# A change to a kernel

A Trainium2 kernel in Tile. Each change is traced through the code before it is run; then its result is given, and at the end why.

## The inputs

From the reference program:

~~~python
D_MODEL = 1024
BATCH = 1
SEQ = 256
DEPTH = 1
HEAD_DIM = 64
N_HEADS_MOBA = 8
N_HEADS_SB = 8
D_MOBA = N_HEADS_MOBA * HEAD_DIM
D_SB = N_HEADS_SB * HEAD_DIM
MOBA_BLOCK = 256
MOBA_TOP_K = 3
Q_CHUNK = 128
ROPE_THETA = 500000.0
ROPE_DIM = HEAD_DIM // 4
D_FF = 2816
FFN_RES = 0.5
EPS = 1e-6
D_IN = 3 * D_MOBA + 3 * D_SB + 2 * D_MODEL
NEG = -1e30
kernel_name = "hybrid_moba_stickbreaking_macaron"
_drawn_inputs = setup_inputs
def setup_inputs(seed: int = 0) -> dict:
    key = jax.random.key(seed)
    ks = jax.random.split(key, 18)
    def w(k, shape, fan_in):
        return jax.random.normal(k, shape, jnp.float32) * fan_in ** -0.5
    def gain(k):
        return 1.0 + 0.05 * jax.random.normal(k, (DEPTH, D_MODEL), jnp.float32)
    return {
        "x": jax.random.normal(ks[0], (BATCH, SEQ, D_MODEL), jnp.float32),
        "positions": jnp.broadcast_to(jnp.arange(SEQ, dtype=jnp.int32), (BATCH, SEQ)),
        "ffn1_norm": gain(ks[1]),
        "ffn1_w_gate": w(ks[2], (DEPTH, D_MODEL, D_FF), D_MODEL),
        "ffn1_w_up": w(ks[3], (DEPTH, D_MODEL, D_FF), D_MODEL),
        "ffn1_w_down": w(ks[4], (DEPTH, D_FF, D_MODEL), D_FF),
        "mix_norm": gain(ks[5]),
        "w_in": w(ks[6], (DEPTH, D_MODEL, D_IN), D_MODEL),
        "b_gate": 0.02 * jax.random.normal(ks[7], (DEPTH, 2 * D_MODEL), jnp.float32),
        "w_branch_moba": w(ks[8], (DEPTH, D_MOBA, D_MODEL), D_MOBA),
        "w_branch_sb": w(ks[9], (DEPTH, D_SB, D_MODEL), D_SB),
        "w_out": w(ks[10], (DEPTH, D_MODEL, D_MODEL), D_MODEL),
        "ffn2_norm": gain(ks[11]),
        "ffn2_w_gate": w(ks[12], (DEPTH, D_MODEL, D_FF), D_MODEL),
        "ffn2_w_up": w(ks[13], (DEPTH, D_MODEL, D_FF), D_MODEL),
        "ffn2_w_down": w(ks[14], (DEPTH, D_FF, D_MODEL), D_FF),
        "final_norm": 1.0 + 0.05 * jax.random.normal(ks[15], (D_MODEL,), jnp.float32),
    }
def setup_inputs(seed=0):
    import zlib
    import numpy as np
    out = dict(_drawn_inputs(seed))
    spreads = {}
    factors = {'b_gate': 8.0, 'ffn2_norm': 3.029}
    for name, (base, spread) in spreads.items():
        noise = np.random.default_rng([zlib.crc32(name.encode()), seed]).standard_normal(out[name].shape)
        drawn = base * np.exp(spread * noise) if base else spread * noise
        out[name] = __import__('jax').numpy.asarray(drawn.astype(out[name].dtype))
    for name, factor in factors.items():
        out[name] = (out[name] * factor).astype(out[name].dtype)
    return out
~~~

## The kernel

This version passes the check below.

~~~python
from contextlib import ExitStack
import concourse.bass as bass
import concourse.tile as tile
from concourse import mybir
from concourse.masks import make_identity
from concourse._compat import with_exitstack
F32 = mybir.dt.float32
F32R = mybir.dt.float32r
BF16 = mybir.dt.bfloat16
I32 = mybir.dt.int32
AF = mybir.ActivationFunctionType
ALU = mybir.AluOpType
AX = mybir.AxisListType
PSUM = bass.MemoryType.PSUM
P = 128
T = 256
D = 1024
FF = 2816
KD = D // P
FB = FF // 256
KF = FF // P
HD = 64
NH = 8
EPS = 1e-6
NEG = -1e30
CH = 2
N_TILES = 376
W_IN = FB * KD + 2 * KF
W_BR = W_IN + 10 * KD
W_OUT = W_BR + 16
W_FFN2 = W_OUT + 2 * KD
TAIL = 4
WB = 10
AHEAD = 7
INV_FREQ = [
    float.fromhex(s)
    for s in (
        "0x1.0p+0", "0x1.8d275ep-3", "0x1.34119p-5", "0x1.ddee9cp-8",
        "0x1.72ba44p-10", "0x1.1f91fp-12", "0x1.be2188p-15", "0x1.5a0f4ep-17",
    )
]
def _inv_two_pi_pieces(n):
    from fractions import Fraction
    rest = 1 / Fraction(
        "6.283185307179586476925286766559005768394338798750211641949889184615632812572417997256"
    )
    out = []
    for _ in range(n):
        e = 0
        while rest * Fraction(2) ** e < 2048:
            e += 1
        piece = Fraction(int(rest * Fraction(2) ** e)) / Fraction(2) ** e
        out.append(float(piece))
        rest -= piece
    return out
TURNS = _inv_two_pi_pieces(5)
TWO_PI = 6.2831850
class Weave:
    def __init__(self):
        self.now = 0
        self.tasks = []
    def add(self, gen, delay=0, long=False):
        self.tasks.append([self.now + delay, gen, long])
    def _step(self, task):
        try:
            d = next(task[1])
        except StopIteration:
            self.tasks.remove(task)
            return True
        task[0] = self.now + max(d, 1)
        return d > 0
    def tick(self):
        self.now += 1
        for task in sorted(self.tasks, key=lambda task: task[2]):
            if task[0] <= self.now and self._step(task):
                return
    def flush(self, long=False):
        while any(long or not task[2] for task in self.tasks):
            self.now += 1
            for task in list(self.tasks):
                if long or not task[2]:
                    self._step(task)
class Weights:
    def __init__(self, nc, pool, stream, gain, bufs, ahead):
        self.nc, self.pool, self.stream, self.gain = nc, pool, stream, gain
        self.bufs, self.ahead = bufs, ahead
        self.loaded = self.ready = self.freed = self.at = 0
        self.raw, self.parts = {}, {}
    def load(self, n):
        while self.loaded < min(n, N_TILES // CH):
            c = self.loaded
            raw = self.pool.tile([P, CH * 512], F32, name=f"raw{c}", tag="raw", bufs=3)
            for j in range(CH if c < 4 else 1):
                s = slice(j * 512, (j + 1) * 512) if c < 4 else slice(0, CH * 512)
                self.nc.sync.dma_start(raw[:, s], self.stream[c, :, s])
            self.raw[c] = raw
            self.loaded += 1
    def split(self):
        i = self.ready
        self.load(i // CH + 1)
        raw = self.raw[i // CH][:, i % CH * 512:i % CH * 512 + 512]
        hi = self.pool.tile([P, 512], F32R, name=f"wh{i}", tag="wh", bufs=self.bufs)
        lo = self.pool.tile([P, 512], F32R, name=f"wl{i}", tag="wl", bufs=self.bufs)
        g = self.gain(i)
        if g is None:
            self.nc.scalar.copy(hi, raw)
            self.nc.vector.tensor_sub(lo, raw, hi.bitcast(F32))
        else:
            self.nc.scalar.activation(hi, raw, AF.Copy, scale=g)
            self.nc.vector.scalar_tensor_tensor(lo, raw, g, hi.bitcast(F32), op0=ALU.mult, op1=ALU.subtract)
        self.parts[i] = hi, lo
        self.ready += 1
        if i % CH == CH - 1:
            del self.raw[i // CH]
            self.load(i // CH + 1 + 3)
    def pump(self):
        if self.ready < min(self.freed + self.bufs, self.at + self.ahead, N_TILES):
            self.split()
    def get(self, i):
        self.at = max(self.at, i)
        while self.ready <= i:
            assert self.ready < self.freed + self.bufs
            self.split()
        return self.parts[i]
    def done(self, i):
        assert i == self.freed
        self.freed += 1
        del self.parts[i]
@with_exitstack
def hybrid_layer_kernel(ctx, tc, x, pos, gains, g_final, bgate, wstream, out):
    nc = tc.nc
    ctx.enter_context(tc.manual_schedule())
    consts = ctx.enter_context(tc.tile_pool(name="consts", bufs=1))
    wpool = ctx.enter_context(tc.tile_pool(name="wpool", bufs=1))
    work = ctx.enter_context(tc.tile_pool(name="work", bufs=1))
    psum = ctx.enter_context(tc.tile_pool(name="psum", bufs=1, space=PSUM))
    def acc_bank(nm):
        return psum.tile([P, 512], F32, name=nm, tag="acc", bufs=3)
    def y_bank(nm):
        return psum.tile([P, 512], F32, name=nm, tag="y", bufs=1)
    def two_banks(nm):
        return psum.tile([P, 1024], F32, name=nm, tag="pr", bufs=2)
    def big(nm, dt=F32R):
        return work.tile([P, 1024], dt, name=nm, tag="big", bufs=24)
    def wide(nm, w=768):
        return work.tile([P, w], F32, name=nm, tag="f", bufs=4)
    def wide_r(nm):
        return work.tile([P, 768], F32R, name=nm, tag="r", bufs=4)
    def row512(nm):
        return work.tile([P, 512], F32, name=nm, tag="tok", bufs=4)
    h = [consts.tile([P, D], F32, name=f"h{t}") for t in range(2)]
    gk = consts.tile([P, 3 * KD], F32, name="gk")
    posi = consts.tile([P, 2], I32, name="posi")
    def gain(i):
        for n, (lo, hi) in enumerate(((0, FB * KD), (W_IN, W_BR), (W_FFN2, W_FFN2 + FB * KD))):
            if lo <= i < hi:
                k = n * KD + (i - lo) % KD
                return gk[:, k:k + 1]
        return None
    W = Weights(nc, wpool, wstream, gain, WB, AHEAD)
    def load_x(t, c):
        s = slice(c * 512, c * 512 + 512)
        nc.sync.dma_start(h[t][:, s], x[t * P:(t + 1) * P, s])
    load_x(0, 0)
    nc.sync.dma_start(gk, gains)
    load_x(0, 1)
    W.load(2)
    load_x(1, 0)
    W.load(3)
    load_x(1, 1)
    nc.sync.dma_start(posi, pos)
    nc.scalar.preload_act_table_set("silu_and_others")
    zeros = consts.tile([P, 512], BF16, name="zeros")
    nc.vector.memset(zeros, 0.0)
    ident = consts.tile([P, P], F32, name="ident")
    make_identity(nc, ident)
    identb = consts.tile([P, P], BF16, name="identb")
    nc.gpsimd.tensor_copy(identb, ident)
    mask_a = consts.tile([P, 2, P], BF16, name="mask_a")
    nc.gpsimd.memset(mask_a, 0.0)
    mask_b = consts.tile([P, 2, P], BF16, name="mask_b")
    nc.gpsimd.memset(mask_b, 0.0)
    for j in range(2):
        nc.gpsimd.affine_select(out=mask_a[:, j, :], in_=mask_a[:, j, :], compare_op=ALU.is_ge, fill=NEG,
                                base=0, pattern=[[-1, P]], channel_multiplier=1)
        nc.gpsimd.affine_select(out=mask_b[:, j, :], in_=mask_b[:, j, :], compare_op=ALU.is_gt, fill=NEG,
                                base=0, pattern=[[1, P]], channel_multiplier=-1)
    ones_f = wide("ones_f", 256)
    nc.gpsimd.memset(ones_f, -1.0)
    nc.gpsimd.affine_select(out=ones_f[:, 0:P], in_=ones_f[:, 0:P], compare_op=ALU.is_ge, fill=0.0,
                            base=0, pattern=[[-1, P]], channel_multiplier=1)
    sums = consts.tile([P, 2 * P], F32R, name="sums")
    nc.gpsimd.tensor_copy(sums, ones_f)
    tri, ones = sums[:, 0:P], sums[:, P:2 * P]
    warm = y_bank("warm")
    def keep_warm(n):
        for _ in range(n):
            nc.tensor.matmul(warm, zeros[:, 0:P], zeros, start=True, stop=True)
    weave = Weave()
    def mm3(o, ah, al, w, first, last):
        wh, wl = w
        nc.tensor.matmul(o, ah, wh, start=first, stop=False)
        nc.tensor.matmul(o, ah, wl, start=False, stop=False)
        nc.tensor.matmul(o, al, wh, start=False, stop=last)
    def unit(o, a, w, first, last):
        mm3(o, a[0], a[1], w, first, last)
        weave.tick()
        W.pump()
    def split(dst_h, dst_l, src, hi_engine=None):
        (hi_engine or nc.scalar.copy)(dst_h, src)
        nc.vector.tensor_sub(dst_l, src, dst_h.bitcast(F32))
    def square(t, ms, cols):
        junk = work.tile([P, D], BF16, name=f"sq_{ms.name}", tag="junk", bufs=1)
        nc.scalar.activation(junk[:, cols], h[t][:, cols], AF.Square, scale=1.0 / 32.0, accum_out=ms)
    def inv_rms(t, nm, r):
        v = consts.tile([P, 4], F32, name=f"v_{nm}{t}")
        m, e = v[:, 0:1], v[:, 1:2]
        square(t, m, slice(0, D))
        yield 4
        nc.vector.tensor_scalar(m, m, EPS, None, op0=ALU.add)
        nc.vector.tensor_scalar(r.bitcast(I32), m.bitcast(I32), -0.5, 1597463007.0, op0=ALU.mult, op1=ALU.add)
        for _ in range(3):
            nc.gpsimd.tensor_mul(e, r, r)
            nc.gpsimd.tensor_mul(e, e, m)
            nc.gpsimd.tensor_scalar(e, e, -0.5, 1.5, op0=ALU.mult, op1=ALU.add)
            nc.gpsimd.tensor_mul(r, r, e)
    class Normed:
        def __init__(self, t, nm):
            self.t, self.nm = t, nm
            self.parts = big(f"{nm}h{t}"), big(f"{nm}l{t}")
            self.r = consts.tile([P, 1], F32, name=f"r_{nm}{t}")
            self.tp = two_banks(f"tp_{nm}{t}")
        def half(self, c, src=None):
            s = slice(c * 512, c * 512 + 512)
            src = h[self.t][:, s] if src is None else src
            for k in range(4):
                nc.tensor.transpose(self.tp[:, c * 512 + k * P:c * 512 + (k + 1) * P], src[:, k * P:(k + 1) * P], ident)
            split(self.parts[0][:, s], self.parts[1][:, s], self.tp[:, s])
        def rms(self, delay=0):
            weave.add(inv_rms(self.t, self.nm, self.r), delay)
        def blk(self, k):
            return [q[:, k * P:(k + 1) * P] for q in self.parts]
    def lagged(n, lag):
        for k in range(n + lag):
            if k < n:
                yield 0, k
            if k >= lag:
                yield 1, k - lag
    def ffn(base, xn, nm, on_half, last=False):
        hts = []
        def hidden(b, banks):
            def evac(t):
                sh = wide(f"sh_{nm}{b}_{t}", 512)
                nc.scalar.activation(sh[:, 0:256], banks[t][:, 0:256], AF.Silu, scale=xn[t].r)
                nc.vector.scalar_tensor_tensor(sh[:, 256:512], banks[t][:, 256:512], xn[t].r, sh[:, 0:256],
                                               op0=ALU.mult, op1=ALU.mult)
                return sh
            return evac
        def transpose_hidden(b, shs):
            tp = two_banks(f"htp_{nm}{b}")
            for j in range(2):
                for t in range(2):
                    nc.tensor.transpose(tp[:, j * 256 + t * P:j * 256 + (t + 1) * P],
                                        shs[t][:, 256 + j * P:256 + (j + 1) * P], ident)
            s = slice(b % 2 * 512, b % 2 * 512 + 512)
            split(hts[b // 2][0][:, s], hts[b // 2][1][:, s], tp[:, 0:512])
            return
            yield
        for b in range(FB):
            if b % 2 == 0:
                hts.append((big(f"hth_{nm}{b}"), big(f"htl_{nm}{b}")))
            banks = {}
            evac = hidden(b, banks)
            shs = [None, None]
            for t, k in lagged(KD, KD if b == 0 else 2):
                if k == 0:
                    banks[t] = acc_bank(f"gu_{nm}{b}_{t}")
                i = base + b * KD + k
                unit(banks[t], xn[t].blk(k), W.get(i), k == 0, k == KD - 1)
                if t == 1:
                    W.done(i)
                if k == KD - 1:
                    shs[t] = evac(t)
            weave.add(transpose_hidden(b, shs), 4)
        base += FB * KD
        banks = {}
        def out_bank(t, c):
            if (t, c) not in banks:
                if (t, c) != (1, 1):
                    banks[t, c] = acc_bank(f"dn_{nm}{t}{c}")
                else:
                    banks[t, c] = two_banks(f"dn_{nm}{t}{c}") if last else y_bank(f"dn_{nm}{t}{c}")
            return banks[t, c]
        def down(t, c, k, i, piece=None):
            o = k % 4 * 256 + t * P
            ht = [q[:, o:o + P] for q in hts[k // 4]]
            w = W.get(i)
            bank = out_bank(t, c)
            if (t, c) == (1, 1) and last:
                for j in range(2) if piece is None else (piece,):
                    mm3(bank[:, j * 512:j * 512 + 256], *ht, [q[:, j * 256:j * 256 + 256] for q in w], k == 0, k == KF - 1)
                weave.tick()
                W.pump()
            else:
                unit(bank, ht, w, k == 0, k == KF - 1)
        def residual(t, c, piece=None):
            if piece is None:
                ps, s = banks[t, c][:, 0:512], slice(c * 512, c * 512 + 512)
            else:
                ps = banks[t, c][:, piece * 512:piece * 512 + 256]
                s = slice(c * 512 + piece * 256, c * 512 + piece * 256 + 256)
            nc.vector.scalar_tensor_tensor(h[t][:, s], ps, 0.5, h[t][:, s], op0=ALU.mult, op1=ALU.add)
        head = KF - TAIL
        for k in range(head):
            for c in range(2):
                for t in range(2):
                    down(t, c, k, base + 2 * k + c)
                W.done(base + 2 * k + c)
        weave.flush()
        for t in range(2):
            for c in range(2):
                pieces = (0, 1) if last and (t, c) == (1, 1) else (None,)
                for piece in pieces:
                    for k in range(head, KF):
                        i = base + 2 * head + c * TAIL + k - head
                        down(t, c, k, i, piece)
                        if t == 1 and piece in (None, 1):
                            W.done(i)
                    residual(t, c, piece)
                    on_half(t, c, piece)
    xn = [Normed(t, "x") for t in range(2)]
    keep_warm(7)
    xn[0].half(0)
    W.split()
    xn[0].half(1)
    keep_warm(6)
    W.split()
    xn[0].rms(1)
    def start_t1():
        for c in range(2):
            xn[1].half(c)
            yield 2
        xn[1].rms(1)
    weave.add(start_t1(), 3)
    cos = consts.tile([P, 2, 16], F32, name="cos")
    sin = consts.tile([P, 2, 16], F32, name="sin")
    def rope_tables():
        g = nc.vector
        pf = consts.tile([P, 2], F32, name="pf")
        g.tensor_copy(pf, posi)
        ang = consts.tile([P, 8, 2], F32, name="ang")
        for i in range(8):
            g.tensor_scalar(ang[:, i, :], pf, INV_FREQ[i], None, op0=ALU.mult)
        yield 1
        ang2 = ang.rearrange("p i t -> p (i t)")
        ah = consts.tile([P, 16], F32R, name="ah")
        g.tensor_copy(ah, ang2)
        parts = consts.tile([P, 2, 16], F32, name="aparts")
        yield 1
        g.tensor_copy(parts[:, 0, :], ah.bitcast(F32))
        g.tensor_sub(parts[:, 1, :], ang2, ah.bitcast(F32))
        parts2 = parts.rearrange("p a b -> p (a b)")
        pr = consts.tile([P, 5, 32], F32, name="pr")
        yield 1
        for i, c in enumerate(TURNS):
            g.tensor_scalar(pr[:, i, :], parts2, c, None, op0=ALU.mult)
        pr2 = pr.rearrange("p a b -> p (a b)")
        rnd = consts.tile([P, 160], F32, name="rnd")
        yield 1
        for magic in (1.5 * 2.0 ** 34, 1.5 * 2.0 ** 23):
            g.tensor_scalar(rnd, pr2, magic, -magic, op0=ALU.add, op1=ALU.add)
            yield 1
            g.tensor_sub(pr2, pr2, rnd)
            yield 1
        f = consts.tile([P, 2, 16], F32, name="turns")
        f2 = f.rearrange("p a b -> p (a b)")
        g.tensor_add(f2, pr[:, 4, :], pr[:, 3, :])
        for i in (2, 1, 0):
            yield 1
            g.tensor_add(f2, f2, pr[:, i, :])
        sc = consts.tile([P, 2, 16], F32, name="sc_turns")
        yield 1
        g.tensor_add(sc[:, 0, :], f[:, 1, :], f[:, 0, :])
        yield 1
        g.tensor_scalar(sc[:, 1, :], sc[:, 0, :], 0.25, None, op0=ALU.add)
        sc2 = sc.rearrange("p a b -> p (a b)")
        magic = 1.5 * 2.0 ** 23
        yield 1
        g.tensor_scalar(rnd[:, 0:32], sc2, magic, -magic, op0=ALU.add, op1=ALU.add)
        yield 1
        g.tensor_sub(sc2, sc2, rnd[:, 0:32])
        trig = consts.tile([P, 2, 8, 2], F32, name="trig")
        yield 2
        nc.scalar.activation(trig.rearrange("p a i t -> p (a i t)"), sc2, AF.Sin, scale=TWO_PI)
        yield 2
        for t in range(2):
            for half in range(2):
                s = slice(half * 8, half * 8 + 8)
                g.tensor_copy(cos[:, t, s], trig[:, 1, :, t])
                g.tensor_scalar(sin[:, t, s], trig[:, 0, :, t], 1.0 if half else -1.0, None, op0=ALU.mult)
    weave.add(rope_tables(), 30)
    un = [None, None]
    def next_norm(dst, nm):
        def on_half(t, c, piece=None):
            def go():
                if dst[t] is None:
                    dst[t] = Normed(t, nm)
                dst[t].half(c)
                if c == 1:
                    dst[t].rms(1)
                return
                yield
            weave.add(go(), 2)
        return on_half
    ffn(0, xn, "f1", next_norm(un, "u"))
    nc.scalar.preload_act_table_set("natural_log_exp_and_others")
    rq = [consts.tile([P, 1], F32, name=f"rq{t}") for t in range(2)]
    def project(bi, evac):
        banks = {}
        for t, k in lagged(KD, KD if bi == 0 else 2):
            if k == 0:
                banks[t] = acc_bank(f"in{bi}_{t}")
                if bi == 0 and t == 1:
                    weave.flush()
            i = W_IN + bi * KD + k
            unit(banks[t], un[t].blk(k), W.get(i), k == 0, k == KD - 1)
            if t == 1:
                W.done(i)
            if k == KD - 1:
                evac(t, banks[t])
    def rotate(dst, t):
        d3 = dst.rearrange("p (h d) -> p h d", d=HD)
        t1 = work.tile([P, NH, 16], F32, name=f"t1_{dst.name}", tag="rot1", bufs=2)
        t2 = work.tile([P, NH, 16], F32, name=f"t2_{dst.name}", tag="rot2", bufs=2)
        g = nc.gpsimd
        g.tensor_mul(t1, d3[:, :, 0:16], cos[:, t, :].unsqueeze(1).to_broadcast([P, NH, 16]))
        g.tensor_mul(t2[:, :, 0:8], d3[:, :, 8:16], sin[:, t, 0:8].unsqueeze(1).to_broadcast([P, NH, 8]))
        g.tensor_mul(t2[:, :, 8:16], d3[:, :, 0:8], sin[:, t, 8:16].unsqueeze(1).to_broadcast([P, NH, 8]))
        g.tensor_add(d3[:, :, 0:16], t1, t2)
    def heads(b0, nm, res, rotary, diagonal):
        for j, which in enumerate("qk"):
            src = {}
            def evac(t, ps, j=j, which=which, src=src):
                dst = row512(f"{which}{nm}{t}")
                if j == 0:
                    if nm == "a":
                        nc.gpsimd.tensor_scalar(rq[t], un[t].r, 0.125, None, op0=ALU.mult)
                    nc.scalar.activation(dst, ps, AF.Copy, scale=rq[t])
                else:
                    nc.scalar.activation(dst, ps, AF.Copy, scale=un[t].r)
                if rotary:
                    rotate(dst, t)
                src[t] = dst
            def turn(which=which, src=src):
                tp = two_banks(f"{which}tp{nm}")
                for pr in range(4):
                    for t in range(2):
                        nc.tensor.transpose(tp[:, pr * 256 + t * P:pr * 256 + (t + 1) * P], src[t][:, pr * P:(pr + 1) * P], ident)
                if which != diagonal:
                    parts = big(f"{which}Th{nm}"), big(f"{which}Tl{nm}")
                    for c in range(2):
                        s = slice(c * 512, c * 512 + 512)
                        split(parts[0][:, s], parts[1][:, s], tp[:, s])
                    res[which] = [[q[:, pr * 256:(pr + 1) * 256] for q in parts] for pr in range(4)]
                else:
                    tp4 = tp.rearrange("p (c t) -> p c t", t=256)
                    for c in range(2):
                        for j in range(2):
                            rows = slice(j * HD, j * HD + HD)
                            dst = [q[rows].rearrange("p (c j t) -> p c j t", c=2, j=2)[:, :, j, :] for q in res["bd"][c]]
                            split(dst[0], dst[1], tp4[rows, c * 2:c * 2 + 2, :])
                    res[which] = [[q[:, pr % 2 * 512:pr % 2 * 512 + 512] for q in res["bd"][pr // 2]] for pr in range(4)]
                return
                yield
            if which == diagonal:
                res["bd"] = [(big(f"bdh{nm}{c}"), big(f"bdl{nm}{c}")) for c in range(2)]
                for c in range(2):
                    for q in res["bd"][c]:
                        for half in range(2):
                            q5 = q[half * HD:(half + 1) * HD].rearrange("p (c j t) -> p c j t", c=2, j=2)
                            nc.gpsimd.memset(q5[:, :, 1 - half, :].bitcast(F32), 0.0)
            project(b0 + j, evac)
            weave.add(turn(), 4)
        vs = big(f"vh{nm}"), big(f"vl{nm}")
        def evac_v(t, ps):
            s = slice(t * 512, t * 512 + 512)
            nc.scalar.activation(vs[0][:, s], ps, AF.Copy, scale=un[t].r)
            nc.vector.scalar_tensor_tensor(vs[1][:, s], ps, un[t].r, vs[0][:, s].bitcast(F32),
                                           op0=ALU.mult, op1=ALU.subtract)
            if t == 1:
                res["v"] = [[q[:, s * 512:(s + 1) * 512] for q in vs] for s in range(2)]
        project(b0 + 2, evac_v)
    def pass3(o, a, b, first, last):
        for i, (p, q) in enumerate(((0, 0), (0, 1), (1, 0))):
            nc.tensor.matmul(o, a[p], b[q], start=first and i == 0, stop=last and i == 2, skip_group_check=True)
    def two(ap, w):
        return ap.rearrange("p (j w) -> p j w", w=w)
    def values(pr, v, w0, w1, y, nm):
        ps = y_bank(f"y_{nm}{pr}")
        ps2 = two(ps, 256)
        pc = slice(pr * P, pr * P + P)
        pass3(ps2, [q[:, pc] for q in v[0]], w0, True, False)
        pass3(ps2[:, :, 128:256], [q[:, pc] for q in v[1]], w1, False, True)
        cs = slice(pr * 256, pr * 256 + 256)
        for j in range(2):
            rows = slice(j * HD, j * HD + HD)
            split(y[0][rows, cs], y[1][rows, cs], ps[rows, j * 256:j * 256 + 256])
    def moba_pair(pr, a, y):
        while "q" not in a or "k" not in a:
            yield 0
        q, k = a["q"][pr], a["k"][pr]
        S = two_banks(f"S{pr}")
        pass3(S[:, 0:512], [e[:, 128:256] for e in q], k, True, False)
        nc.tensor.matmul(two(S[:, 0:512], 256)[:, :, 128:256], identb, mask_a, start=False, stop=True, skip_group_check=True)
        pass3(two(S[:, 512:768], 128), [e[:, 0:128] for e in q], [two(e, 256)[:, :, 0:128] for e in k], True, False)
        nc.tensor.matmul(two(S[:, 512:768], 128), identb, mask_a, start=False, stop=True, skip_group_check=True)
        st = consts.tile([P, 12], F32, name=f"st{pr}")
        nc.vector.reduce_max(st[:, 0:2], two(S[:, 0:512], 256), axis=AX.X, negate=True)
        nc.vector.reduce_max(st[:, 2:4], two(S[:, 512:768], 128), axis=AX.X, negate=True)
        p = wide(f"p{pr}")
        pieces = [slice(0, 256), slice(256, 512), slice(512, 640), slice(640, 768)]
        for i, s in enumerate(pieces):
            nc.scalar.activation(p[:, s], S[:, s], AF.Exp, bias=st[:, i:i + 1], accum_out=st[:, 4 + i:5 + i])
        yield 4
        nc.vector.reciprocal(st[:, 8:12], st[:, 4:8])
        for i, s in enumerate(pieces):
            nc.vector.tensor_scalar(p[:, s], p[:, s], st[:, 8 + i:9 + i], None, op0=ALU.mult)
        yield 4
        tp = two_banks(f"ptp{pr}")
        for i, o in enumerate((512, 0, 128, 640, 256, 384)):
            nc.tensor.transpose(tp[:, i * P:(i + 1) * P], p[:, o:o + P], ident)
        ph, pl = wide_r(f"ph{pr}"), wide_r(f"pl{pr}")
        split(ph, pl, tp[:, 0:768])
        yield 4
        while "v" not in a:
            yield 0
        w = [two(e, 384) for e in (ph, pl)]
        values(pr, a["v"], [e[:, :, 0:256] for e in w], [e[:, :, 256:384] for e in w], y, "a")
    def stick_pair(pr, b, y):
        while "q" not in b or "k" not in b:
            yield 0
        q, k = b["q"][pr], b["k"][pr]
        z = two_banks(f"z{pr}")
        z0, z1 = two(z[:, 0:512], 256), two(z[:, 512:768], 128)
        pass3(z[:, 0:512], [e[:, 0:128] for e in k], q, True, False)
        nc.tensor.matmul(z0[:, :, 0:128], identb, mask_b, start=False, stop=False, skip_group_check=True)
        pass3(z1, [e[:, 128:256] for e in k], [two(e, 256)[:, :, 128:256] for e in q], True, False)
        nc.tensor.matmul(z1, identb, mask_b, start=False, stop=False, skip_group_check=True)
        zz = z[:, 0:768]
        e = wide(f"e{pr}")
        nc.scalar.activation(e, zz, AF.Abs)
        nc.scalar.activation(e, e, AF.Exp, scale=-1.0)
        nc.scalar.activation(e, e, AF.Ln, bias=1.0)
        yield 5
        sp = wide(f"sp{pr}")
        nc.vector.scalar_tensor_tensor(sp, zz, 0.0, e, op0=ALU.max, op1=ALU.add)
        sh, sl = wide_r(f"sh{pr}"), wide_r(f"sl{pr}")
        split(sh, sl, sp, nc.vector.tensor_copy)
        yield 4
        for i, s in enumerate((sh, sl)):
            s1 = two(s[:, 512:768], 128)
            nc.tensor.matmul(z[:, 0:512], tri, s[:, 0:512], start=False, stop=False, skip_group_check=True)
            nc.tensor.matmul(z1, tri, s1, start=False, stop=i == 1, skip_group_check=True)
            nc.tensor.matmul(z0[:, :, 128:256], ones, s1, start=False, stop=i == 1, skip_group_check=True)
        w = wide(f"w{pr}")
        nc.scalar.activation(w, zz, AF.Exp)
        yield 4
        wh, wl = wide_r(f"wwh{pr}"), wide_r(f"wwl{pr}")
        split(wh, wl, w, nc.vector.tensor_copy)
        yield 4
        while "v" not in b:
            yield 0
        values(pr, b["v"], [two(e[:, 0:512], 256) for e in (wh, wl)], [two(e[:, 512:768], 128) for e in (wh, wl)], y, "b")
    a, b, ys = {}, {}, {}
    def lane(j):
        for pr in (j, j + 2):
            if "a" not in ys:
                ys["a"] = big("yah"), big("yal")
            yield from moba_pair(pr, a, ys["a"])
            yield 1
        for pr in (j, j + 2):
            if "b" not in ys:
                ys["b"] = big("ybh"), big("ybl")
            yield from stick_pair(pr, b, ys["b"])
            yield 1
    weave.add(lane(0), 36, long=True)
    weave.add(lane(1), 42, long=True)
    heads(0, "a", a, True, "k")
    heads(3, "b", b, False, "q")
    gates = {}
    for gi in range(4):
        bg = work.tile([P, 512], F32, name=f"bg{gi}", tag="bg", bufs=2)
        src = bgate[gi * 512:(gi + 1) * 512]
        nc.gpsimd.dma_start(bg, bass.AP(tensor=src.tensor, offset=src.offset, ap=[[0, P], [1, 512]]))
        def evac_g(t, ps, gi=gi, bg=bg):
            if gi % 2 == 0:
                gates[gi // 2, t] = big(f"gate{gi}_{t}", F32)
            g = gates[gi // 2, t][:, gi % 2 * 512:gi % 2 * 512 + 512]
            nc.vector.scalar_tensor_tensor(g, ps, un[t].r, bg, op0=ALU.mult, op1=ALU.add)
        project(6 + gi, evac_g)
    merged = {(t, c): row512(f"m{t}{c}") for t in range(2) for c in range(2)}
    def yk(y, k, t):
        return [q[:, k * 256 + t * P:k * 256 + (t + 1) * P] for q in y]
    def gate_half(br, t, c):
        return gates[br, t][:, c * 512:c * 512 + 512]
    for c in range(2):
        banks = {}
        for t, k in lagged(4, 2):
            if k == 0:
                banks[t] = acc_bank(f"ba{t}{c}")
            i = W_BR + c * 4 + k
            unit(banks[t], yk(ys["a"], k, t), W.get(i), k == 0, k == 3)
            if t == 1:
                W.done(i)
        if c == 0:
            weave.flush(long=True)
            for br in range(2):
                for t in range(2):
                    nc.scalar.activation(gates[br, t], gates[br, t], AF.Sigmoid)
        for t in range(2):
            nc.vector.tensor_mul(merged[t, c], banks[t], gate_half(0, t, c))
    mn = [None, None]
    def merge(t, c, ps):
        mb = wide(f"mb{t}{c}", 512)
        nc.vector.tensor_mul(mb, ps, gate_half(1, t, c))
        nc.vector.tensor_add(merged[t, c], merged[t, c], mb)
        def go():
            if mn[t] is None:
                mn[t] = Normed(t, "m")
            mn[t].half(c, merged[t, c])
            return
            yield
        weave.add(go(), 3)
    for t in range(2):
        for c in range(2):
            ps = acc_bank(f"bb{t}{c}")
            for k in range(4):
                i = W_BR + 8 + c * 4 + k
                unit(ps, yk(ys["b"], k, t), W.get(i), k == 0, k == 3)
                if t == 1:
                    W.done(i)
            merge(t, c, ps)
    zn = [None, None]
    on_half = next_norm(zn, "z")
    for c in range(2):
        s = slice(c * 512, c * 512 + 512)
        for t in range(2):
            if (t, c) == (1, 0):
                weave.flush()
            ps = acc_bank(f"wo{t}{c}")
            for k in range(KD):
                i = W_OUT + c * KD + k
                unit(ps, mn[t].blk(k), W.get(i), k == 0, k == KD - 1)
                if t == 1:
                    W.done(i)
            nc.vector.tensor_add(h[t][:, s], ps, h[t][:, s])
            on_half(t, c)
    gB = big("gB", F32)
    nc.gpsimd.dma_start(gB, bass.AP(tensor=g_final.tensor, offset=g_final.offset, ap=[[0, P], [1, D]]))
    fin = {}
    def finish(t, c, piece):
        if c == 0:
            fin[t] = (consts.tile([P, 8], F32, name=f"fin{t}"), [])
            if t == 0:
                nc.scalar.preload_act_table_set("natural_log_exp_and_others")
        st, done = fin[t]
        cols = slice(c * 512, c * 512 + 512) if piece is None else slice(c * 512 + piece * 256, c * 512 + piece * 256 + 256)
        n = len(done)
        square(t, st[:, n:n + 1], cols)
        nc.vector.tensor_mul(h[t][:, cols], h[t][:, cols], gB[:, cols])
        done.append(cols)
        part, m, e, r = st[:, 4:5], st[:, 5:6], st[:, 6:7], st[:, 7:8]
        if n == 0:
            nc.vector.tensor_scalar(part, st[:, 0:1], EPS, None, op0=ALU.add)
        if cols.stop < D:
            if n > 0:
                nc.vector.tensor_add(part, part, st[:, n:n + 1])
            return
        nc.scalar.activation(r, st[:, n:n + 1], AF.Ln, bias=part)
        nc.scalar.activation(r, r, AF.Exp, scale=-0.5)
        nc.vector.tensor_add(m, part, st[:, n:n + 1])
        nc.vector.scalar_tensor_tensor(e, r, m, r, op0=ALU.mult, op1=ALU.mult)
        nc.vector.tensor_scalar(e, e, -0.5, 1.5, op0=ALU.mult, op1=ALU.add)
        nc.vector.tensor_mul(r, r, e)
        rows = slice(t * P, (t + 1) * P)
        o = [row512(f"o{t}{i}") for i in range(2)]
        nc.vector.tensor_scalar(o[0], h[t][:, 0:512], r, None, op0=ALU.mult)
        nc.scalar.activation(o[1], h[t][:, 512:1024], AF.Copy, scale=r)
        nc.sync.dma_start(out[rows, 0:512], o[0])
        nc.scalar.dma_start(out[rows, 512:1024], o[1])
    ffn(W_FFN2, zn, "f2", finish, last=True)
def kernel(**inputs):
    import numpy as np
    import concourse.bacc as bacc
    from concourse.bass_utils import run_bass_kernel_spmd
    a = {k: np.asarray(v) for k, v in inputs.items()}
    def tiles(w, c0, c1):
        return [w[k * P:(k + 1) * P, c0:c1] for k in range(w.shape[0] // P)]
    def ffn_tiles(n):
        g, u, d = a[f"ffn{n}_w_gate"][0], a[f"ffn{n}_w_up"][0], a[f"ffn{n}_w_down"][0]
        res = []
        for b in range(FB):
            c0, c1 = b * 256, (b + 1) * 256
            res += [np.concatenate(z, axis=1) for z in zip(tiles(g, c0, c1), tiles(u, c0, c1))]
        halves = [tiles(d, 0, 512), tiles(d, 512, 1024)]
        for k in range(KF - TAIL):
            res += [halves[0][k], halves[1][k]]
        return res + halves[0][KF - TAIL:] + halves[1][KF - TAIL:]
    st = ffn_tiles(1)
    for b in range(10):
        st += tiles(a["w_in"][0], b * 512, (b + 1) * 512)
    wa, wb, wo = (a[n][0] for n in ("w_branch_moba", "w_branch_sb", "w_out"))
    for w in (wa, wb, wo):
        st += tiles(w, 0, 512) + tiles(w, 512, 1024)
    st += ffn_tiles(2)
    assert len(st) == N_TILES
    stream = np.ascontiguousarray(
        np.stack(st).reshape(N_TILES // CH, CH, P, 512).transpose(0, 2, 1, 3).reshape(N_TILES // CH, P, CH * 512))
    gains = np.ascontiguousarray(
        np.concatenate([a[n][0].reshape(KD, P) for n in ("ffn1_norm", "mix_norm", "ffn2_norm")]).T)
    arrays = {
        "x": np.ascontiguousarray(a["x"][0]),
        "pos": np.ascontiguousarray(a["positions"][0].reshape(2, P).T),
        "gains": gains,
        "g_final": np.ascontiguousarray(a["final_norm"]),
        "bgate": np.ascontiguousarray(a["b_gate"][0]),
        "wstream": stream,
    }
    nc = bacc.Bacc("TRN2", target_bir_lowering=False, num_devices=1)
    aps = {n: nc.dram_tensor(f"in_{n}", v.shape, mybir.dt.from_np(v.dtype), kind="ExternalInput").ap()
           for n, v in arrays.items()}
    out = nc.dram_tensor("out_0", (T, D), F32, kind="ExternalOutput").ap()
    with tile.TileContext(nc) as tc:
        hybrid_layer_kernel(tc, *aps.values(), out)
    r = run_bass_kernel_spmd(nc, [{f"in_{n}": v for n, v in arrays.items()}], core_ids=[0])
    return r.results[0]["out_0"].reshape(1, T, D)
~~~

## The check

Each version is built for the chip and then run in the instruction-level simulator with its race detector on. The run must end, and the outputs must be finite and agree with the reference within bounds. A version can fail by a data race, a semaphore race, a deadlock, NaN or inf, wrong values, a read of memory that it has not written, or a refusal by the build. The simulator fills memory that was never written with NaN and refuses most reads of bytes that still belong to an earlier tile. Tile gives a tile its slot at its first write; tiles of one tag take their slots in the order in which the code first writes them, while other ready work may be reordered; a deadlock over slots is found when the kernel is built.

## Change 1, to the kernel above

~~~diff
--- before.py
+++ after.py
@@ -81,7 +81,8 @@
                 if long or not task[2]:
                     self._step(task)
 class Weights:
-    def __init__(self, nc, pool, stream, gain, bufs, ahead):
+    def __init__(self, nc, pool, early, stream, gain, bufs, ahead):
+        self.early = early
         self.nc, self.pool, self.stream, self.gain = nc, pool, stream, gain
         self.bufs, self.ahead = bufs, ahead
         self.loaded = self.ready = self.freed = self.at = 0
@@ -89,7 +90,7 @@
     def load(self, n):
         while self.loaded < min(n, N_TILES // CH):
             c = self.loaded
-            raw = self.pool.tile([P, CH * 512], F32, name=f"raw{c}", tag="raw", bufs=3)
+            raw = self.early(f"raw{c}") if c < 6 else self.pool.tile([P, CH * 512], F32, name=f"raw{c}", tag="raw", bufs=3)
             for j in range(CH if c < 4 else 1):
                 s = slice(j * 512, (j + 1) * 512) if c < 4 else slice(0, CH * 512)
                 self.nc.sync.dma_start(raw[:, s], self.stream[c, :, s])
@@ -157,17 +158,18 @@
                 k = n * KD + (i - lo) % KD
                 return gk[:, k:k + 1]
         return None
-    W = Weights(nc, wpool, wstream, gain, WB, AHEAD)
+    W = Weights(nc, wpool, lambda nm: big(nm, F32), wstream, gain, WB, AHEAD)
     def load_x(t, c):
         s = slice(c * 512, c * 512 + 512)
         nc.sync.dma_start(h[t][:, s], x[t * P:(t + 1) * P, s])
     load_x(0, 0)
     nc.sync.dma_start(gk, gains)
     load_x(0, 1)
-    W.load(2)
+    W.load(3)
     load_x(1, 0)
-    W.load(3)
+    W.load(4)
     load_x(1, 1)
+    W.load(6)
     nc.sync.dma_start(posi, pos)
     nc.scalar.preload_act_table_set("silu_and_others")
     zeros = consts.tile([P, 512], BF16, name="zeros")
@@ -229,13 +231,13 @@
             self.t, self.nm = t, nm
             self.parts = big(f"{nm}h{t}"), big(f"{nm}l{t}")
             self.r = consts.tile([P, 1], F32, name=f"r_{nm}{t}")
-            self.tp = two_banks(f"tp_{nm}{t}")
         def half(self, c, src=None):
             s = slice(c * 512, c * 512 + 512)
             src = h[self.t][:, s] if src is None else src
+            tp = two_banks(f"tp_{self.nm}{self.t}{c}")[:, 0:512]
             for k in range(4):
-                nc.tensor.transpose(self.tp[:, c * 512 + k * P:c * 512 + (k + 1) * P], src[:, k * P:(k + 1) * P], ident)
-            split(self.parts[0][:, s], self.parts[1][:, s], self.tp[:, s])
+                nc.tensor.transpose(tp[:, k * P:(k + 1) * P], src[:, k * P:(k + 1) * P], ident)
+            return lambda: split(self.parts[0][:, s], self.parts[1][:, s], tp)
         def rms(self, delay=0):
             weave.add(inv_rms(self.t, self.nm, self.r), delay)
         def blk(self, k):
@@ -281,7 +283,7 @@
                     W.done(i)
                 if k == KD - 1:
                     shs[t] = evac(t)
-            weave.add(transpose_hidden(b, shs), 4)
+            weave.add(transpose_hidden(b, shs), 6)
         base += FB * KD
         banks = {}
         def out_bank(t, c):
@@ -289,7 +291,9 @@
                 if (t, c) != (1, 1):
                     banks[t, c] = acc_bank(f"dn_{nm}{t}{c}")
                 else:
-                    banks[t, c] = two_banks(f"dn_{nm}{t}{c}") if last else y_bank(f"dn_{nm}{t}{c}")
+                    banks[t, c] = y_bank(f"dn_{nm}{t}{c}")
+                    if last:
+                        banks[t, c] = banks[t, c], two_banks(f"dn_{nm}{t}{c}b")
             return banks[t, c]
         def down(t, c, k, i, piece=None):
             o = k % 4 * 256 + t * P
@@ -298,7 +302,7 @@
             bank = out_bank(t, c)
             if (t, c) == (1, 1) and last:
                 for j in range(2) if piece is None else (piece,):
-                    mm3(bank[:, j * 512:j * 512 + 256], *ht, [q[:, j * 256:j * 256 + 256] for q in w], k == 0, k == KF - 1)
+                    mm3(bank[j][:, 0:256], *ht, [q[:, j * 256:j * 256 + 256] for q in w], k == 0, k == KF - 1)
                 weave.tick()
                 W.pump()
             else:
@@ -307,7 +311,7 @@
             if piece is None:
                 ps, s = banks[t, c][:, 0:512], slice(c * 512, c * 512 + 512)
             else:
-                ps = banks[t, c][:, piece * 512:piece * 512 + 256]
+                ps = banks[t, c][piece][:, 0:256]
                 s = slice(c * 512 + piece * 256, c * 512 + piece * 256 + 256)
             nc.vector.scalar_tensor_tensor(h[t][:, s], ps, 0.5, h[t][:, s], op0=ALU.mult, op1=ALU.add)
         head = KF - TAIL
@@ -329,18 +333,20 @@
                     residual(t, c, piece)
                     on_half(t, c, piece)
     xn = [Normed(t, "x") for t in range(2)]
-    keep_warm(7)
-    xn[0].half(0)
+    keep_warm(5)
+    xn[0].half(0)()
     W.split()
-    xn[0].half(1)
+    half1 = xn[0].half(1)
     keep_warm(6)
-    W.split()
-    xn[0].rms(1)
+    for _ in range(3):
+        W.split()
+    half1()
+    xn[0].rms(5)
     def start_t1():
         for c in range(2):
-            xn[1].half(c)
+            xn[1].half(c)()
             yield 2
-        xn[1].rms(1)
+        xn[1].rms(4)
     weave.add(start_t1(), 3)
     cos = consts.tile([P, 2, 16], F32, name="cos")
     sin = consts.tile([P, 2, 16], F32, name="sin")
@@ -405,7 +411,7 @@
             def go():
                 if dst[t] is None:
                     dst[t] = Normed(t, nm)
-                dst[t].half(c)
+                dst[t].half(c)()
                 if c == 1:
                     dst[t].rms(1)
                 return
@@ -627,7 +633,7 @@
         def go():
             if mn[t] is None:
                 mn[t] = Normed(t, "m")
-            mn[t].half(c, merged[t, c])
+            mn[t].half(c, merged[t, c])()
             return
             yield
         weave.add(go(), 3)
~~~

### Trace

1. The diff, hunk by hunk.
 - `Weights.__init__` gains `early`.
 - `load` takes raw0..raw5 from `early` (tag `big`, 24 slots) and raw6 onward from tag `raw` (3 slots).
 - The `W = Weights(...)` line passes `lambda nm: big(nm, F32)`.
 - The opening loads become `W.load(3)`, `W.load(4)`, `W.load(6)`, all on the sync queue.
 - `Normed` drops `self.tp`. Each `half` takes its own `two_banks` tile (tag `pr`, 2 slots of two banks) and returns a closure that does the split.
 - The `transpose_hidden` delay goes from 4 to 6 ticks.
 - `out_bank` for (1,1) in the last FFN becomes a pair: a `y` bank and a `pr` tile. `down` and `residual` index it.
 - The startup has `keep_warm(5)`, a deferred `half1()`, three `W.split()` calls, `xn[0].rms(5)` and `xn[1].rms(4)`.
 - `next_norm` and `merge` call the returned closure.

2. Raw tiles in `big`. Is the shape right? `big` gives [128, 1024] F32, and `CH * 512` is 1024, so it matches. `big` is defined above the `W =` line. The `gates` tiles already use F32 under this tag. First writes in order are raw0..raw5 (6 slots), xh0/xl0/xh1/xl1 (10), six hidden pairs (22), then four `u` tiles, which make 26. The 25th and 26th reuse slots of raw0 and raw1. Their last readers are splits 0..3, issued at startup long before. No cycle follows, because those readers need nothing from `u`.

3. Trips of `load`. After split 1, `self.load(0 + 4)` finds `loaded` = 6 and does nothing. After split 5 it asks for 6, again nothing. After split 7 it asks for 7, so raw6 is the first tile of tag `raw`. Splits 9 and 11 bring raw7 and raw8. Split 13 brings raw9, whose slot is raw6's, last read by split 13 itself. A middle trip, i = 101 (c = 50), asks for 54 and brings raw53, which reuses raw50's slot just read. The end is bounded by `N_TILES // CH` = 188.
 `del self.raw[...]` only drops the name. `c < 4` still loads in two halves covering all 1024 columns, so nothing is left unwritten.

4. Weight slots at startup. One split plus three gives `ready` = 4, against `freed + bufs` = 10. Splits 0..3 read raw0 and raw1, loaded by `W.load(3)`. `gk` is loaded before them. This closes.

5. PSUM of the startup. tp_x00 takes pr slot 0 and tp_x01 slot 1. The deferred `half1()` is called before `start_t1` first asks for tp_x10, which reuses slot 0 after `xn[0].half(0)()` has emitted both of its reads. tp_x11 reuses slot 1, whose reads `half1()` emitted. The closure binds `s` and `tp` of its own call. `xn[0].parts` is full before the first `unit`.

6. When is `xn[0].r` written, and when is it first read? The writer is the second step of `inv_rms`, after `yield 4`: `nc.vector.tensor_scalar(r.bitcast(I32), ...)`. The first reader is `evac(0)` in block 0: `nc.scalar.activation(sh[:, 0:256], ..., AF.Silu, scale=xn[t].r)`. Both positions come from weave ticks.
 `weave.now` is 0 at startup, since only `unit` and the last FFN's `down` tick. `xn[0].rms(5)` sets that task to time 5. `start_t1` is set to 3 and `rope_tables` to 30.

7. The reader's tick. For b = 0 the lag is `KD` = 8, so `lagged(8, 8)` yields (0,0)..(0,7) first and then (1,0)..(1,7). Each `unit` calls `weave.tick()` once. After (0,7) `now` is 8, and `if k == KD - 1: shs[t] = evac(t)` runs at once. So `evac(0)` is emitted after tick 8 and before tick 9.

8. Ticks by hand.
 - 1 and 2: nothing is due.
 - 3: `start_t1` does half 0 and yields 2, due 5.
 - 4: nothing.
 - 5: the rms task comes first in the list. It emits `square` and yields 4, so `task[0]` = 5 + 4 = 9. `_step` returns True and the tick ends.
 - 6: `start_t1` does half 1, due 8.
 - 7: nothing.
 - 8: the rms task is due at 9, so it is skipped. `start_t1` adds `xn[1].rms(4)`, due 12, and ends.
 `evac(0)` is emitted here.
 - 9: the rms task resumes and only now emits the writes of `r`.

9. Does some other line write `xn[0].r` earlier? `self.r = consts.tile([P, 1], F32, ...)` only names it. `square` writes `m`, the first column of `v`, and not `r`. There is no `weave.flush()` between startup and block 0. In the version before, `rms(1)` put `square` at tick 1 and the resume at tick 5, three ticks ahead of `evac(0)`. Under `rms(5)` the Silu and the following `scalar_tensor_tensor` both take `r` as a per-partition operand ahead of its first write in program order. Dependency tracking then makes the write wait for the reads and not the reverse. The tile has no earlier writer to wait on.

10. The same question for t = 1: rms due 12, `square` at 12, resume at 16. `evac(1)` follows unit (1,7) at tick 16, after that tick's work. The write precedes the read by exactly that tick, so this side holds.

11. `transpose_hidden` with delay 6. Block 1 onward has 16 units, so block b's transposes are emitted inside block b+1. Tag `f` holds 4 tiles and at most three are live. Block 9's task (k = 18, 19) fires during block 10. Block 10's (k = 20, 21) fires in the loop over `range(head)`, before `weave.flush()` and the tail. Its pr slot is the one that dn_f211b does not hold.

12. The pair of banks. `down` writes `bank[j][:, 0:256]` and `residual` reads `banks[t, c][piece][:, 0:256]`. The two halves accumulate in different banks, so neither start flag clears the other's bits, which the Trainium skill's PSUM page describes as cleared over the whole 2 KiB bank. For `last`, piece is never None at (1,1). The non-last path still has a plain tile. The attention's `y` tiles are all read before FFN 2.

13. The remaining `half` calls in `next_norm` and `merge` run their closure at once. Each takes a fresh pr tile whose previous user has been read, and they close.

14. Weighing. One fault stands and it does not depend on timing: block 0's evacuation for t = 0 reads `r_x0` one tick before the instructions that write it are emitted. The bytes are never written at that point, so the forecast is a read of unwritten memory, met ahead of any NaN it would spread into the output.

Verdict before the run: it reads memory that it has not written, or goes out of bounds (chance of passing: 4 in 100).

### Result

The version read memory that it had not written, or went out of bounds.

~~~text
RuntimeError: Attempt to read data for sbuf tensor r_x0_129 (id: 25) accessed memory that's uninitialized
~~~

## Trying a fix

Steps 6 to 9 of the trace already found this. The message's `r_x0_129` is `xn[0].r`: `xn[0].rms(5)` puts its writes at tick 9, while `evac(0)` reads it after tick 8. The repair here brings the resume to tick 8 or earlier, so with `yield 4` kept the delay may be at most 4.

~~~diff
--- before.py
+++ after.py
@@ -342,5 +342,5 @@
         W.split()
     half1()
-    xn[0].rms(5)
+    xn[0].rms(4)
     def start_t1():
         for c in range(2):
~~~

`square` now comes at tick 4 and the writes of `r` at tick 8, before `evac(0)`. `start_t1` keeps ticks 3 and 5, ends at 7, and sets the second norm to 11, which resumes at 15, before `evac(1)` at 16. No tile is added. The margin at tick 8 is thin, but the tick precedes the evacuation inside the same `unit` step. A fault hidden in the reuse of `big` or in the last FFN's split banks is the remaining risk. Chance of passing: 92 in 100.

The patched version passed the check.

The run confirms that a delay of 4 passes; the patched version was not run on a chip. The patch cures the fault: the writes of `r` are now traced at tick 8, inside the last t = 0 unit and ahead of `evac(0)`. It gives up one tick of the delay of 5. Changing `yield 4` to `yield 3` in `inv_rms` would also do by count (5 + 3 = 8), not run. No hunk of change 1 was tested alone.

## Why change 1 failed

The rule comes from the code and the check: Tile orders accesses by the order traced, so a read emitted before its writer gets no wait for it. Before the change nothing but the tick count, 1 + 4 against the evacuation after tick 8, kept the write of the scale in front.

A chip would be harmed: the scale would be whatever bytes SBUF held, spoiling block 0's hidden values for the first 128 rows (not run).

The trace in hindsight. The forecast was right and by the real cause. Steps 6 to 9 decided it and hold. For t = 1, step 10's resume at 16 was in time in the failing version. Step 12's "piece is never None at (1,1)" holds for `residual` but not for every call of `down`: the loop over `range(head)` calls `down` without a piece, and `down` then writes both banks. In the patched version `start_t1` does half 1 at tick 5, where the failing version did it at tick 6, and ends at tick 7, so the t = 1 resume comes at 15. By step 2's count the six hidden pairs bring `big` to 22 tiles, two `u` tiles fill its 24 slots, and the 25th and 26th need slots used before. The pass of the patched version supports what the trace found of the raw tiles in `big`, the `pr` halves and the paired banks, since the repair leaves those as they were.

To carry over. When a change shifts delays in a tick-driven emitter, count the tick at which each value's writer is emitted against the tick of its first reader, including block 0, where the lag differs. Tile keeps the order traced of conflicting accesses, right or wrong.
